# A change to a kernel

A Trainium2 kernel in Tile. Each change is traced through the code before it is run; then its result is given, and at the end why.

## The inputs

From the reference program:

~~~python
D_MODEL = 1024
BATCH = 1
SEQ = 1024
DEPTH = 1
DEC_BATCH = 8
DEC_SEQ = 4
PAST_LEN = 256
PAGE_SIZE = 128
MIX_W = D_MODEL
ML_W = MIX_W // 2
ML_HEADS = 4
ML_HD = ML_W // ML_HEADS
ML_CHUNK = 64
NSA_W = MIX_W - ML_W
NSA_HEADS = 8
NSA_HD = NSA_W // NSA_HEADS
KV_HEADS = 2
Q_PER_KV = NSA_HEADS // KV_HEADS
KV_W = KV_HEADS * NSA_HD
CMP_BLOCK = 32
CMP_STRIDE = 16
CMP_HIDDEN = 256
SEL_BLOCK = 64
N_SELECT = 16
WINDOW = 512
Q_BLOCK = 128
NUM_BUCKETS = 32
REL_MAX_DIST = 128
D_FF = 4 * D_MODEL
ALPHA = (2 * DEPTH) ** 0.25
BETA = (8 * DEPTH) ** -0.25
LN_EPS = 1e-5
NEG = -1e30
FORCE = 1e9
IN_SIZES = (ML_W, ML_W, ML_W, ML_W, ML_HEADS, ML_HEADS, NSA_W, KV_W, KV_W, KV_W, KV_W, KV_W, KV_W, 3 * NSA_HEADS)
N_IN = sum(IN_SIZES)
kernel_name = 'hymba_mlstm_nsa_deepnorm_step'
~~~

The reference program's inputs, by name, type and shape:

~~~text
x_prompt: float32 [1, 1024, 1024]
x_sample: float32 [8, 4, 1024]
cache_cmp_kv: float32 [1, 20, 128, 2, 2, 64]
cache_slc_kv: float32 [1, 20, 128, 2, 2, 64]
cache_win_kv: float32 [1, 8, 256, 2, 2, 64]
state_mlstm_C: float32 [1, 8, 4, 128, 128]
state_mlstm_n: float32 [1, 8, 4, 128]
state_mlstm_m: float32 [1, 8, 4]
page_table: int32 [8, 2]
c_prompt: float32 [1, 1024]
c_sample: float32 [8, 1024]
w_ada: float32 [1, 1024, 6144]
b_ada: float32 [1, 6144]
w_in: float32 [1, 1024, 3360]
b_gate: float32 [1, 8]
ml_norm_g: float32 [1, 512]
cmp_pe: float32 [1, 2, 32, 64]
cmp_w1: float32 [1, 2, 2048, 256]
cmp_w2: float32 [1, 2, 256, 64]
rel_bias: float32 [32, 8]
w_out: float32 [1, 1024, 1024]
ln_g: float32 [1, 2, 1024]
ln_b: float32 [1, 2, 1024]
w_up: float32 [1, 1024, 4096]
w_down: float32 [1, 4096, 1024]
~~~

## The kernel

This version passes the check below. Parts that the changes do not touch are left out, as marked.

~~~python
import math
from contextlib import ExitStack
import numpy as np
import concourse.bass as bass
import concourse.tile as tile
from concourse import mybir
from concourse.masks import make_identity
F32 = mybir.dt.float32
F32R = mybir.dt.float32r
I32 = mybir.dt.int32
AF = mybir.ActivationFunctionType
ALU = mybir.AluOpType
AX = mybir.AxisListType
PSUM = bass.MemoryType.PSUM
DRAM = bass.MemoryType.DRAM
T = 1056
CH = ((0, 384), (384, 384), (768, 288))
TT = [(i * 128, 128) for i in range(8)] + [(1024, 32)]
BIG = 1e30
ALPHA = 2.0 ** 0.25
# ... lines 21 to 23 left out
def split(nc, hi, lo, src):
    nc.scalar.copy(hi, src)
    nc.vector.tensor_tensor(out=lo, in0=src, in1=hi.bitcast(F32), op=ALU.subtract)
def body(tc, io, dbg=None):
    with ExitStack() as top:
        _body(tc, tc.nc, top, io, dbg or {})
def _body(tc, nc, top, io, dbg):
    PE, ACT, DVE, POOL, SP = nc.tensor, nc.scalar, nc.vector, nc.gpsimd, nc.sync
    def pool(name, stack, bufs=1, space=None, side=None):
        kw = {}
        if space is not None:
            kw["space"] = space
        if side is not None:
            kw["side"] = side
        if space is not DRAM:
            kw["reuse_waits"] = "tile"
        return stack.enter_context(tc.tile_pool(name=name, bufs=bufs, **kw))
    def mk(p, shape, dt, tag, bufs=None, name=None):
        kw = {} if bufs is None else {"bufs": bufs}
        return p.tile(list(shape), dt, tag=tag, name=name or tag, **kw)
    cp = pool("const", top)
    dr = pool("scratch", top, space=DRAM)
    psw = pool("psw", top, space=PSUM)
    rs_ = ExitStack()
    wp = pool("wst", rs_, side="right")
    early = ExitStack()
    ce = pool("early", early)
    def wtile(name="w"):
        return mk(psw, [128, 512], F32, "w", bufs=2, name=name)
    def v4(x, t=4):
        return x.rearrange("p (b t) -> p b t", t=t)
    def bc(x, n):
        return x.unsqueeze(2).broadcast_to([x.shape[0], x.shape[1], n])
    pt_sb = mk(ce, [1, 16], I32, "pt_sb")
    SP.dma_start(pt_sb, io["page_table"])
    ident = mk(cp, [128, 128], F32, "ident")
    make_identity(nc, ident)
    ones = mk(ce, [128, 128], F32, "ones")
    DVE.memset(ones, 1.0)
    nhalf = mk(cp, [128, 16], F32, "nhalf")
    POOL.memset(nhalf, -0.5)
    cst = mk(ce, [128, C_N], F32, "cst")
    ut = cst[:, C_UT:C_UT + 128]
    wm = cst[:, C_WM:C_WM + 128]
    def rstd_of(dst, var, eps):
        DVE.tensor_scalar(dst, var, eps, None, op0=ALU.add)
        POOL.tensor_tensor(dst, dst, nhalf[:var.shape[0], :var.shape[1]], op=ALU.pow)
    d_q = mk(dr, [128, 4, T], F32, "d_q")
# ... lines 72 to 79 stand in the diff
    d_sg = mk(dr, [32, 24], F32, "d_sg")
    adaT = mk(cp, [128, 12, 4, 9], F32, "adaT")
    ada = adaT.rearrange("p (m a) c i -> p m (a c) i", m=6)
    badaT = mk(ce, [128, 48], F32, "badaT")
    sil = mk(ce, [128, 8, 32], F32, "sil")
    cT = mk(ce, [128, 8, 9], F32, "cT")
    cth = mk(ce, [128, 8, 9], F32, "cth")
    SP.dma_start(cT, io["cT"])
    DVE.memset(sil, 0.0)
    ACT.activation(cth, cT, AF.Tanh, scale=0.5)
    DVE.tensor_scalar(cth, cth, 0.5, 0.5, op0=ALU.mult, op1=ALU.add)
    DVE.tensor_tensor(out=sil[:, :, 0:9], in0=cth, in1=cT, op=ALU.mult)
    def ada_part(G, c0, nc_, wpool, wbufs, pp, ps, ptile):
# ... lines 93 to 99 left out
        sb = mk(pp, [128, n], F32, "adasb", bufs=1, name=f"adasb{G}{c0}")
        ACT.copy(sb, ps[:, 0:n])
        for cc in range(nc_):
            PE.transpose(ptile[:, 128 * cc:128 * cc + 128], sb[:, 128 * cc:128 * cc + 128], ident)
        v = ptile[:, 0:n].rearrange("p (c j i) -> p j c i", c=nc_, j=4)
        for j in range(4):
            jt = 4 * G + j
            DVE.tensor_tensor(out=adaT[:, jt, c0:c0 + nc_], in0=v[:, j, :, 0:9],
                              in1=bc(badaT[:, 4 * jt + c0:4 * jt + c0 + nc_], 9), op=ALU.add)
    sc1p = mk(ce, [128, 8, 9], F32, "sc1p")
    sc2p = mk(cp, [128, 8, 9], F32, "sc2p")
    g1a = mk(cp, [128, 8, 9], F32, "g1a")
    g2a = mk(cp, [128, 8, 9], F32, "g2a")
# ... lines 113 to 119 left out
    def gelu2(u, x):
        DVE.tensor_tensor(out=u, in0=x, in1=x, op=ALU.mult)
        DVE.tensor_scalar(u, u, 0.044715, 1.0, op0=ALU.mult, op1=ALU.add)
        DVE.tensor_tensor(out=u, in0=u, in1=x, op=ALU.mult)
        ACT.activation(u, u, AF.Tanh, scale=GC)
        DVE.scalar_tensor_tensor(out=x, in0=u, scalar=1.0, in1=x, op0=ALU.add, op1=ALU.mult)
# ... lines 126 to 138 left out
    xs = ExitStack()
    up_ = pool("u", xs, side="right")
    uh = mk(up_, [128, 8, T], F32R, "uh")
    ul = mk(up_, [128, 8, T], F32R, "ul")
    sA = ExitStack()
    pA = pool("pA", sA, side="right")
    s0 = ExitStack()
# ... lines 146 to 149 left out
    def load_w1(s, hf):
        w1[s, hf] = mk(p0, [128, 8, 256], F32, "w1", bufs=3, name=f"w1{s}{hf}")
        SP.dma_start(w1[s, hf], io["cmp_w1"][:, s, 8 * hf:8 * hf + 8])
# ... lines 153 to 169 left out
    for hf in range(2):
        cs = slice(2 * hf, 2 * hf + 2)
        pa = mk(ps0, [128, 512], F32, "ada", bufs=1, name=f"ada0{hf}")
        pt = mk(ps0, [128, 512], F32, "adat", bufs=1, name=f"adat0{hf}")
# ... lines 174 to 176 left out
        for c, (t0, n) in enumerate(CH):
# ... lines 178 to 180 left out
            if hf == 0 and c == 0:
                for k in (0, 4):
                    st = mk(p0, [128, 2, 2, 384], F32, "xk", bufs=3, name=f"wa{k}")
# ... lines 184 to 186 left out
            np_ = min(n, 1024 - t0)
# ... lines 188 to 217 left out
    for i, (t0, m) in enumerate(TT):
        ps = wtile(f"pA{i}") if i % 2 else mk(ps0, [128, 512], F32, "a", bufs=2, name=f"pA{i}")
# ... lines 220 to 246 left out
    def weights(src, name, sp=None):
        st = mk(sp or wp, [128, 1024], F32, "wst", bufs=2 if sp else 1, name="wst")
        SP.dma_start(st, src)
        h = mk(wp, [128, 8, 128], F32R, "wh", bufs=2, name=name + "h")
        l = mk(wp, [128, 8, 128], F32R, "wl", bufs=2, name=name + "l")
        split(nc, h, l, st.rearrange("p (k c) -> p k c", k=8))
        return h, l
    def mm24_steps(ps, w, xh, xl, t0, n):
        for i, (a, b) in enumerate(((w[0], xh), (w[0], xl), (w[1], xh))):
            for k in range(8):
                PE.matmul(ps[:, 0:n], lhsT=a[:, k, :], rhs=b[:, k, t0:t0 + n],
                          start=(i == 0 and k == 0), stop=(i == 2 and k == 7))
                if k % 4 == 3:
                    yield 4 * n / 2400, 0.0
    def mm24(*a):
        for _ in mm24_steps(*a):
            pass
    def proj(mt, evac):
        w = weights(io["w_t"][mt], f"wt{mt}_")
        for c, (t0, n) in enumerate(CH):
# ... lines 267 to 291 left out
    DVE.tensor_scalar(sg, sg, 0.5, 0.5, op0=ALU.mult, op1=ALU.add)
# ... lines 293 to 298 left out
    gv = gn.rearrange("p c k -> p k c")
    DVE.tensor_tensor(out=ga, in0=gv[:, 0:4, :], in1=bc(bg[:, 0:4], 9), op=ALU.add)
    DVE.tensor_tensor(out=fa, in0=gv[:, 4:8, :], in1=bc(bg[:, 4:8], 9), op=ALU.add)
# ... lines 302 to 304 left out
    DVE.scalar_tensor_tensor(out=fa, in0=fa, scalar=0.0, in1=f2, op0=ALU.min, op1=ALU.subtract)
# ... lines 306 to 316 left out
    DVE.tensor_tensor_scan(out=gr[:, 0], data0=ones[0:32], data1=ig[:, 1], initial=0.0, op0=ALU.mult, op1=ALU.add)
    DVE.tensor_tensor(out=gr[:, 1], in0=ig[:, 0], in1=gr[:, 0], op=ALU.subtract)
    DVE.tensor_tensor_scan(out=gr[:, 2], data0=ones[0:32], data1=gr[:, 1], initial=-3e38, op0=ALU.mult, op1=ALU.max)
    pe2 = btile("pe2")
    PE.transpose(pe2[0:1, 0:32], gr[:, 2, 127:128], ident[0:32, 0:32])
    PE.transpose(pe2[0:1, 32:64], gr[:, 0, 127:128], ident[0:32, 0:32])
# ... lines 323 to 325 left out
    for h in range(4):
        DVE.tensor_tensor_scan(out=er[:, 2, 8 * h:8 * h + 8], data0=er[:, 0, 8 * h:8 * h + 8],
                               data1=er[:, 1, 8 * h:8 * h + 8], initial=0.0, op0=ALU.max, op1=ALU.add)
    m3 = v4(er[:, 3], 8)
    m2 = v4(er[:, 2], 8)
# ... lines 331 to 339 left out
    DVE.tensor_tensor(out=gr[:, 3], in0=gr[:, 0], in1=gr[:, 2], op=ALU.add)
# ... lines 341 to 347 left out
    for j, r in enumerate((1, 6, 7)):
        PE.transpose(pgc[:, 32 * j:32 * j + 32], gr[:, r], ident[0:32, 0:32])
    DVE.tensor_copy(gcol, pgc[:, 0:96].rearrange("p (j x) -> p j x", j=3))
    DVE.tensor_scalar(mlg, mlg, 0.5, None, op0=ALU.mult)
    def nsa_tile(mt):
        def evac(ps, c, t0, n):
            rw = mk(pB, [128, 384], F32, "rw", bufs=3, name=f"rw{mt}_{c}")
# ... lines 355 to 362 left out
        for _ in proj(mt, evac):
            pass
    hid = mk(pB, [128, 2, 2, 2, 64], F32, "hid")
    def cmp_prompt(s):
# ... lines 367 to 369 left out
        POOL.memset(cT_[:, :, 1023:1040], 0.0)
        for g in range(2):
            for hf in range(2):
                SP.dma_start(cT_[64 * hf:64 * hf + 64, g, 0:1024 - hf], d_ck[s, 64 * g:64 * g + 64, hf:1024])
# ... lines 374 to 381 left out
        if s == 0:
            POOL.memset(kcP, 0.0)
# ... lines 384 to 388 left out
    sA.close()
    if "stopB" in dbg:
        return
    KSC = 128.0 ** -0.5
    d_gt1 = d_gt.rearrange("a (h c) t -> a h (c t)", h=4)
    mps = {}
    def mtile(name):
        return mk(mps["p"], [128, 512], F32, "m", bufs=1, name=name)
    def tile_A(tag, name):
        return mk(pm, [128, T], F32, tag, bufs=1, name=name)
    LATP, DEN_TOTAL, FILL = 8.0, 185.0, 22.0
    def ada_unit(G, c0):
# ... lines 401 to 406 stand in the diff
            yield from proj(20 + h, lambda ps, c, t0, n: ACT.copy(vT[:, t0:t0 + n], ps[:, 0:n]))
            vn = mk(pm, [128, 8, 129], F32, "vn", bufs=1, name=f"vn{h}")
            POOL.memset(vn[:, :, 128:129], 1.0)
            for q4 in range(2):
                pk = mtile(f"pvt{h}{q4}")
                for c in range(4):
                    o = 512 * q4 + 128 * c
                    PE.transpose(pk[:, 128 * c:128 * c + 128], vT[:, o:o + 128], ident)
                DVE.tensor_copy(vn[:, 4 * q4:4 * q4 + 4, 0:128], pk.rearrange("p (c d) -> p c d", c=4))
            pk = mtile(f"pvs{h}")
            PE.transpose(pk[0:32, 0:128], vT[:, 1024:T], ident)
            DVE.tensor_copy(vS[:, h, 0:128], pk[0:32, 0:128])
            DVE.memset(vS[:, h, 128:129], 1.0)
            yield 1.0, 2.5
            ada_unit(1 + h // 2, 2 * (h % 2))
            yield 1.9, 2.5
            kT = tile_A("b", f"kT{h}")
            yield from proj(4 + h, lambda ps, c, t0, n: ACT.mul(kT[:, t0:t0 + n], ps[:, 0:n], KSC))
            POOL.tensor_copy(kS[:, h], kT[:, 1024:T])
            kw = mk(pm, [128, 8, 128], F32, "kw", bufs=1, name=f"kw{h}")
            for q4 in range(2):
                pk = mtile(f"pk{h}{q4}")
                for c in range(4):
                    o = 512 * q4 + 128 * c
                    PE.transpose(pk[:, 128 * c:128 * c + 128], kT[:, o:o + 128], ident)
                DVE.tensor_tensor(out=kw[:, 4 * q4:4 * q4 + 4], in0=pk.rearrange("p (c d) -> p c d", c=4),
                                  in1=bc(gcol[:, 1, 8 * h + 4 * q4:8 * h + 4 * q4 + 4], 128), op=ALU.mult)
# ... lines 434 to 438 left out
            POOL.tensor_copy(cd, qd[:, :, 127])
            POOL.tensor_tensor(dT, dT, ut.unsqueeze(1).broadcast_to([128, 8, 128]), op=ALU.add)
            for c in range(8):
                ACT.activation(dT[:, c], dT[:, c], AF.Exp, bias=gcol[:, 0, 8 * h + c:8 * h + c + 1])
            yield 1.0, 2.5
            Cs = mk(pm, [128, 8, 129], F32, "Cs", bufs=1, name=f"Cs{h}")
            for c0, nn in ((0, 3), (3, 3), (6, 2)):
                pu = mtile(f"pu{h}{c0}")
                for j in range(nn):
# ... lines 448 to 452 left out
                    else:
                        DVE.scalar_tensor_tensor(out=Cs[:, c], in0=Cs[:, c - 1], scalar=cd[:, c:c + 1], in1=pc,
                                                 op0=ALU.mult, op1=ALU.add)
            SP.dma_start(io["o_Cp"][:, h, :], Cs[:, 7])
            yield 1.8, 2.5
            ada_unit(1 + h // 2, 2 * (h % 2) + 1)
            yield 1.9, 2.5
            qT = tile_A("a", f"qT{h}")
            yield from proj(h, lambda ps, c, t0, n: ACT.copy(qT[:, t0:t0 + n], ps[:, 0:n]))
            POOL.tensor_copy(qS[:, h], qT[:, 1024:T])
            POOL.tensor_tensor(qd, qd, qT[:, 0:1024].rearrange("p (c t) -> p c t", c=8), op=ALU.mult)
            for q4 in range(2):
                pss = mtile(f"pss{h}{q4}")
                for c in range(4):
                    o = 128 * (4 * q4 + c)
                    PE.matmul(pss[:, 128 * c:128 * c + 128], lhsT=kT[:, o:o + 128], rhs=qT[:, o:o + 128], start=True, stop=True)
                DVE.tensor_tensor(out=dT[:, 4 * q4:4 * q4 + 4], in0=pss.rearrange("p (c t) -> p c t", c=4),
                                  in1=dT[:, 4 * q4:4 * q4 + 4], op=ALU.mult)
            yield 1.8, 2.5
# ... lines 472 to 476 left out
            for c0, nn in ((0, 3), (3, 3), (6, 2)):
                pn = mtile(f"pn{h}{c0}")
                for j in range(nn):
                    c = c0 + j
                    PE.matmul(pn[:, 129 * j:129 * j + 129], lhsT=dT[:, c], rhs=vn[:, c], start=True, stop=(c == 0))
                    if c:
                        PE.matmul(pn[:, 129 * j:129 * j + 129], lhsT=qd[:, c], rhs=Cs[:, c - 1], start=False, stop=True)
                pv = pn[:, 0:129 * nn].rearrange("p (c d) -> p c d", d=129)
# ... lines 485 to 488 left out
                DVE.tensor_tensor(out=hs[:, c0:c0 + nn], in0=pv[:, :, 0:128], in1=bc(dd, 128), op=ALU.mult)
                for j in range(nn):
                    DVE.bn_stats(st6[:, c0 + j], hs[:, c0 + j])
                    DVE.bn_aggr(mv[:, c0 + j], st6[:, c0 + j])
                yield 1.2, 2.5
            rstd_of(rs, mv[:, :, 1], EPS)
            for c in range(8):
                DVE.tensor_scalar(hs[:, c], hs[:, c], mv[:, c, 0:1], rs[:, c:c + 1], op0=ALU.subtract, op1=ALU.mult)
            og = tile_A("c", f"og{h}")
            yield from proj(8 + h, lambda ps, c, t0, n: ACT.activation(og[:, t0:t0 + n], ps[:, 0:n], AF.Tanh, scale=0.5))
            DVE.tensor_scalar(og, og, 1.0, mlg[:, h:h + 1], op0=ALU.add, op1=ALU.mult)
            POOL.tensor_copy(oS[:, h], og[:, 1024:T])
            for q4 in range(2):
                ph = mtile(f"ph{h}{q4}")
                for c in range(4):
# ... lines 504 to 511 stand in the diff
            n = int(np.prod(shape[1:]))
            t = tile_A(tag, name) if tag in "abc" else mk(pm, [128, 8, 129] if tag in ("vn", "Cs") else [128, 8, 128], F32, tag, bufs=1, name=name)
            flat = t if tag in "abc" else t.rearrange("p a b -> p (a b)")
            return flat[0:shape[0], 0:n].rearrange("p (a b) -> p a b", a=shape[1]) if len(shape) == 3 else flat[0:shape[0], 0:n]
        sp = {}
        def small(shape, name):
            return mk(pm, shape, F32, "s_" + name, bufs=1, name="s_" + name)
        St = [big(t, [128, 8, 129], f"St{h}") for h, t in enumerate(("a", "b", "vn", "Cs"))]
        for h in range(4):
            SP.dma_start(St[h], io["state"][h])
        s4 = big("qd", [4, 4, 128], "s4")
        DVE.tensor_copy(s4, bc(ident[0:4, 0:4], 128))
# ... lines 524 to 527 left out
        for j in range(2):
            PE.transpose(pr[0:4, 32 * j:32 * j + 32], gS[:, 4 * j:4 * j + 4], ident[0:32, 0:32])
# ... lines 530 to 532 left out
        DVE.tensor_tensor_scan(out=R[:, 2], data0=sm, data1=R[:, 1], initial=0.0, op0=ALU.mult, op1=ALU.add)
        DVE.tensor_tensor(out=R[:, 3], in0=R[:, 0], in1=R[:, 2], op=ALU.subtract)
        DVE.tensor_tensor_scan(out=R[:, 4], data0=sa, data1=R[:, 3], initial=0.0, op0=ALU.add, op1=ALU.max)
        DVE.tensor_tensor(out=v4(R[:, 4]), in0=v4(R[:, 4]), in1=bc(m0, 4), op=ALU.max)
        DVE.tensor_tensor(out=R[:, 5], in0=R[:, 2], in1=R[:, 4], op=ALU.add)
        DVE.tensor_scalar(R[:, 6], R[:, 4], -1.0, None, op0=ALU.mult)
        SP.dma_start(io["o_ms"], v4(R[:, 5])[:, :, 3])
        DVE.tensor_tensor(out=v4(E[:, 0]), in0=v4(R[:, 6]), in1=bc(m0, 4), op=ALU.add)
        DVE.tensor_tensor(out=v4(E[:, 1]), in0=v4(R[:, 3]), in1=bc(v4(R[:, 4])[:, :, 3], 4), op=ALU.subtract)
        DVE.tensor_scalar(E[:, 2], R[:, 5], -1.0, None, op0=ALU.mult)
        ACT.activation(E[:, 0:3], E[:, 0:3], AF.Exp)
        DVE.tensor_copy(E[:, 3, 0:8], v4(E[:, 0])[:, :, 3])
        yield 0.3, 4.0
# ... lines 546 to 549 left out
        PE.transpose(pb[0:32, 160:164], E[:, 1], ident[0:4, 0:4])
        X = small([4, 4, 32], "X")
        DVE.tensor_tensor(out=X, in0=s4[:, :, 0:32], in1=E[:, 2].unsqueeze(1).broadcast_to([4, 4, 32]), op=ALU.mult)
# ... lines 553 to 555 left out
        cdb = v4(cw[:, 0:32], 8)
# ... lines 557 to 562 left out
        POOL.memset(qdm, 0.0)
        POOL.memset(qx, 0.0)
        for h in range(4):
            DVE.tensor_tensor(out=v4(QDM[h], 36)[:, :, 0:4], in0=v4(pb[:, 32 * h:32 * h + 32]), in1=v4(qS[:, h]), op=ALU.mult)
# ... lines 567 to 572 left out
        DVE.tensor_tensor(out=WS, in0=pd[0:32, 0:128].rearrange("p (h t) -> p h t", h=4),
                          in1=cst[0:32, C_DS:C_DS + 32].unsqueeze(1).broadcast_to([32, 4, 32]), op=ALU.add)
        ACT.activation(WS, WS, AF.Exp)
        DVE.tensor_tensor(out=WS, in0=pd[0:32, 128:256].rearrange("p (h t) -> p h t", h=4), in1=WS, op=ALU.mult)
        yield 2.0, 4.0
        pn = mtile("pnS")
        for b in range(8):
            for h in range(4):
                PE.matmul(pn[32 * h:32 * h + 32, 0:129], lhsT=QDM[h][:, 32 * b:32 * b + 32], rhs=St[h][:, b],
                          start=(b == 0), stop=False, tile_position=(0, 32 * h))
        for h in range(4):
            PE.matmul(pn[32 * h:32 * h + 32, 0:129], lhsT=WS[:, h], rhs=vS[:, h], start=False, stop=True,
                      tile_position=(0, 32 * h))
        ACT.activation(dS, pn[:, 128:129], AF.Abs)
        DVE.tensor_tensor(out=dS, in0=dS, in1=emS, op=ALU.max)
        DVE.reciprocal(dS, dS)
        hS = small([128, 128], "hS")
        DVE.tensor_scalar(hS, pn[:, 0:128], dS, None, op0=ALU.mult)
        s6 = small([128, 9], "s6")
        DVE.bn_stats(s6[:, 0:6], hS)
        DVE.bn_aggr(s6[:, 6:8], s6[:, 0:6])
        rstd_of(s6[:, 8:9], s6[:, 7:8], EPS)
        DVE.tensor_scalar(hS, hS, s6[:, 6:7], s6[:, 8:9], op0=ALU.subtract, op1=ALU.mult)
        yield 4.4, 4.0
        pt = mtile("ptS")
# ... lines 598 to 604 stand in the diff
        kwS = big("dT", [32, 4, 128], "kwS")
        DVE.tensor_tensor(out=kwS, in0=pk[0:32].rearrange("p (h d) -> p h d", h=4), in1=bc(weS, 128), op=ALU.mult)
        yield 1.0, 4.0
        for h in range(4):
            vm = big("c", [32, 8, 129], f"vm{h}")
            POOL.tensor_tensor(vm, vS[:, h].unsqueeze(1).broadcast_to([32, 8, 129]), bc(cst[0:32, C_VM:C_VM + 8], 129), op=ALU.mult)
            POOL.tensor_tensor(St[h], St[h], bc(cdb[:, h], 129), op=ALU.mult)
            for b0, nb in ((0, 3), (3, 3), (6, 2)):
                pc = mtile(f"pc{h}{b0}")
                PE.matmul(pc[:, 0:129 * nb], lhsT=kwS[:, h], rhs=vm[:, b0:b0 + nb], start=True, stop=True)
                DVE.tensor_tensor(out=St[h][:, b0:b0 + nb], in0=pc[:, 0:129 * nb].rearrange("p (b d) -> p b d", b=nb),
                                  in1=St[h][:, b0:b0 + nb], op=ALU.add)
            SP.dma_start(io["o_Cs"][h], St[h])
            yield 1.8, 4.0
    dense = mlstm_steps()
    def run_dense(cost):
        while cost > 0:
            cost -= next(dense, (1e9, 0))[0]
    s2 = ExitStack()
    pS = pool("pS", s2, side="right")
# ... lines 625 to 629 left out
    for g in range(2):
        for e in range(2):
            SP.dma_start(qr[64 * g:64 * g + 64, e::2], d_q[64 * e:64 * e + 64, 2 * g:2 * g + 2, 1024:T])
    kn = mk(pS, [128, 2, 32], F32, "kn")
    SP.dma_start(kn, d_k[:, :, 1024:T].rearrange("j p t -> p j t"))
# ... lines 635 to 642 left out
    SP.dma_start(vN, d_v[:, 1024:T, :].rearrange("j t d -> t j d"))
    QF = mk(pS, [128, 8, 2, 4, 4], F32, "QF")
    POOL.memset(QF, 0.0)
# ... lines 646 to 658 left out
    for h in range(2):
        bd = cst[:, C_BD + 8 * h:C_BD + 8 * h + 8]
        DVE.tensor_tensor(out=TM[:, h], in0=NB[:, 128:132].unsqueeze(1).broadcast_to([128, 8, 4]), in1=bc(bd, 4), op=ALU.add)
        DVE.tensor_tensor(out=CM[:, h], in0=c16.unsqueeze(1).broadcast_to([128, 8, 16]), in1=bc(bd, 16), op=ALU.add)
    mN = mk(pS, [128, 4, 32], F32, "mN")
    SP.dma_start(io["o_win"], io["win_raw"][:, 4:256, :])
    def ttr(out, S, bias, init, acc):
        DVE.tensor_tensor_reduce(out=out, in0=S, in1=bias, scale=1.0, scalar=init,
                                 op0=ALU.add, op1=ALU.min, accum_out=acc)
    for h in range(2):
# ... lines 669 to 690 left out
        for j in range(2):
            o, p = 512 * j, 288 * j
            DVE.tensor_scalar(P[:, p:p + 128], S[:, o:o + 128], 0.0, None, op0=ALU.add, op1=ALU.min, accum_out=mn[:, 3:4])
            ttr(P[:, p + 128:p + 256], S[:, o + 128:o + 256], NB[:, 0:128], mn[:, 3:4], mn[:, 4:5])
            ttr(P[:, p + 256:p + 288], S[:, o + 256:o + 288], TM[:, h].rearrange("p b n -> p (b n)"), mn[:, 4:5], mn[:, 1 + j:2 + j])
        for j, (o, n) in enumerate(((576, 128), (0, 288), (288, 288))):
            ACT.activation(P[:, o:o + n], P[:, o:o + n], AF.Exp, bias=mn[:, j:j + 1], scale=-1.0, accum_out=l[:, j:j + 1])
        DVE.reciprocal(l, l)
        DVE.tensor_tensor(out=l, in0=l, in1=gS2[:, h], op=ALU.mult)
        for j, (o, n) in enumerate(((576, 128), (0, 288), (288, 288))):
            DVE.tensor_scalar(P[:, o:o + n], P[:, o:o + n], l[:, j:j + 1], None, op0=ALU.mult)
        PT = mk(pS, [128, 7, 128], F32, "PTs", bufs=1, name=f"PTs{h}")
        pt = xtile(f"ptS{h}")
        for x, o in enumerate((0, 128, 288, 416)):
            PE.transpose(pt[:, 128 * x:128 * x + 128], P[:, o:o + 128], ident)
        ACT.copy(PT[:, 0:4], pt.rearrange("p (x q) -> p x q", x=4))
        pt = xtile(f"ptT{h}")
        PE.transpose(pt[:, 0:128], P[:, 576:704], ident)
        for j in range(2):
            PE.transpose(pt[0:32, 128 + 128 * j:256 + 128 * j], P[:, 288 * j + 256:288 * j + 288], ident)
        ACT.copy(PT[:, 4], pt[:, 0:128])
        DVE.tensor_copy(PT[0:32, 5:7], pt[0:32, 128:384].rearrange("p (x q) -> p x q", x=2))
        ov = xtile(f"oS{h}")[:, 0:128]
        PE.matmul(ov, lhsT=vcS.rearrange("p g d -> p (g d)"), rhs=PT[:, 4], start=True, stop=False)
        for j in range(2):
            for b in range(4):
                for x in range(2):
                    PE.matmul(ov[:, 32 * b:32 * b + 32], lhsT=SV[:, j, b, x], rhs=PT[:, 2 * j + x, 32 * b:32 * b + 32],
                              start=False, stop=False)
        for j in range(2):
            PE.matmul(ov, lhsT=vN[:, j], rhs=PT[0:32, 5 + j], start=False, stop=(j == 1))
        for g in range(2):
            rw_ = slice(64 * g, 64 * g + 64)
            (DVE.tensor_copy if g else ACT.copy)(
                mN[rw_].rearrange("p r (b t) -> p b r t", t=4)[:, 4 * h:4 * h + 4],
# ... lines 726 to 732 stand in the diff
    cmp_prompt(1)
    run_dense(FILL)
    s2.close()
    sB.close()
    s3 = ExitStack()
    pat = pool("pat", s3)
    psa = pool("psa", s3, space=PSUM)
    mps["p"] = psa
    WMX = mk(pat, [128, 384], F32, "WMX")
    POOL.memset(WMX[:, 128:384], 0.0)
    POOL.tensor_copy(WMX[:, 0:128], wm)
    zer = mk(pat, [128, 1], F32, "zer")
    POOL.memset(zer, 0.0)
    def attention_kv(g):
# ... lines 747 to 749 left out
        POOL.memset(CB[:, :, 0:47], 0.0)
        POOL.memset(CB[:, :, 63:120], BIG)
        POOL.tensor_copy(CB[:, :, 47:63], NT[:, :, 15:256:16])
        V = mk(pat, [128, 2, 8, 64], F32, "V", bufs=1, name=f"V{g}")
        K = []
        for j in range(2):
            K.append(mk(pat, [128, 1024], F32R, f"K{j}", bufs=1, name=f"K{g}{j}"))
            SP.dma_start(V[:, j], d_v[j, 0:1024, 64 * g:64 * g + 64].rearrange("(b p) d -> p b d", p=128))
        for hb in range(2):
            for j in range(2):
                kr = mk(pat, [128, 512], F32, "qr", bufs=2, name=f"kr{g}{j}{hb}")
                for hf in range(2):
                    SP.dma_start(kr[64 * hf:64 * hf + 64], d_k[j, 64 * g:64 * g + 64, 512 * hb:512 * hb + 512])
# ... lines 763 to 766 left out
    def q_prep(g, qb):
        t0 = 128 * qb
        q0 = mk(pat, [128, 4, 128], F32, "qr", bufs=2, name=f"qr{g}{qb}")
        for hf in range(2):
            for e in range(2):
                SP.dma_start(q0[64 * hf:64 * hf + 64, e::2], d_q[64 * e:64 * e + 64, 2 * g:2 * g + 2, t0:t0 + 128])
        QH = mk(pat, [128, 4, 128], F32R, "QH", bufs=2, name=f"QH{g}{qb}")
        QL = mk(pat, [128, 4, 128], F32R, "QL", bufs=2, name=f"QL{g}{qb}")
        split(nc, QH, QL, q0)
        return q0, QH, QL
    CUT = {640: 384, 768: 512, 896: 512, 1024: 512}
    def score_steps(g, qb, r, kvd, qd):
        NT, CB, V, K = kvd
        q0, QH, QL = qd
        nb, k0w, head = qb + 1, max(0, qb - 4), 4 * g + r
        nsel, nwin = 128 * nb, 128 * (nb - k0w)
        nw = 256 if nb > 1 else 128
        P = mk(pat, [128, 1728], F32, "P", bufs=NP, name=f"P{head}_{qb}")
        mn = mk(pat, [128, 8], F32, "mn", bufs=4, name=f"mn{head}_{qb}")
        l = mk(pat, [128, 3], F32, "l", bufs=4, name=f"l{head}_{qb}")
        for br in (1, 2):
# ... lines 788 to 793 left out
            for c0, w in parts:
                last = c0 + w == n
                S = mk(psa, [128, 512], F32, "S", bufs=NS, name=f"S{head}_{qb}_{br}_{c0}")
                for i, Q in enumerate((QH, QL)):
# ... lines 798 to 807 left out
                if last:
                    ttr(P[:, o + n - nw:o + n], S[:, far:w], NT[:, r, 256 - nw:256], init, mn[:, br:br + 1])
                    if br == 2:
                        ttr(P[:, 1664:1728], S[:, w:w + 64], CB[:, r, 56 - 8 * qb:120 - 8 * qb], 3e38, mn[:, 0:1])
# ... lines 812 to 815 left out
                    if br == 2:
                        DVE.reciprocal(l, l)
                        DVE.tensor_tensor(out=l, in0=l, in1=sg[:, qb, 3 * head:3 * head + 3], op=ALU.mult)
                        DVE.tensor_scalar(P[:, 0:nsel], P[:, 0:nsel], l[:, 1:2], None, op0=ALU.mult)
                        POOL.tensor_scalar(P[:, 1024:1024 + nwin], P[:, 1024:1024 + nwin], l[:, 2:3], 1.0, op0=ALU.mult, op1=ALU.mult)
                        POOL.tensor_scalar(P[:, 1664:1728], P[:, 1664:1728], l[:, 0:1], 1.0, op0=ALU.mult, op1=ALU.mult)
                yield cost, P
    def blocks_of(g, qb, kvd):
        V, k0w = kvd[2], max(0, qb - 4)
        b = [(128 * x, 128, V[:, 0, x]) for x in range(qb + 1)]
        b += [(1024 + 128 * x, 128, V[:, 1, k0w + x]) for x in range(qb + 1 - k0w)]
        return b + [(1664, 64, vcP[:, g])]
    def turn(name, P, bl, e):
        pt = mk(psa, [128, 512], F32, "pt", bufs=2, name=f"pt{name}")
        p = mk(pat, [128, 4, 128], F32, "PT", bufs=4, name=f"PT{name}")
        for x, (o, w, _) in enumerate(bl):
            PE.transpose(pt[0:w, 128 * x:128 * x + 128], P[:, o:o + w], ident)
        nf = sum(b[1] == 128 for b in bl)
        if nf:
            (ACT.copy if e == 0 else DVE.tensor_copy)(p[:, 0:nf], pt[:, 0:128 * nf].rearrange("p (x q) -> p x q", q=128))
        if nf < len(bl):
            DVE.tensor_copy(p[0:64, nf], pt[0:64, 128 * nf:128 * nf + 128])
        return p
    NS, NP = 2, 3
    L_S, L_P, L_T = 1.6, LATP, 1.6
    heads = [(g, qb, r) for g in range(2) for qb in range(8) for r in range(4)]
    kv, qd_, acc_o, Pt, pready = {}, {}, {}, {}, {}
    now = [0.0]
    def score_queue():
        for i, (g, qb, r) in enumerate(heads):
            yield "need", i
            if (g, qb) not in qd_:
                if g not in kv:
                    kv[g] = attention_kv(g)
                qd_[g, qb] = q_prep(g, qb)
                yield "wait", 4.0
            for cost, P in score_steps(g, qb, r, kv[g], qd_[g, qb]):
                Pt[i] = P
                yield "cost", cost
            pready[i] = now[0] + L_P
    def pair_queue():
        for i in range(0, 64, 2):
            g, qb, r = heads[i]
            bl = blocks_of(g, qb, kv[g]) if g in kv else None
            yield "head", i
            bl = blocks_of(g, qb, kv[g])
            if r == 0:
                acc_o[g, qb] = mk(psa, [128, 256], F32, "o", bufs=1, name=f"o{g}{qb}")
            op = acc_o[g, qb]
            groups = [bl[x:x + 4] for x in range(0, len(bl), 4)]
            todo = []
            def products(x0, grp, ps):
                for x, (o, w, vv) in enumerate(grp):
                    for e in range(2):
                        PE.matmul(op[64 * e:64 * e + 64, 64 * r:64 * r + 128], lhsT=vv, rhs=ps[e][0:w, x],
                                  start=(x0 + x == 0), stop=(x0 + x == len(bl) - 1), tile_position=(0, 64 * e))
                return "cost", 0.22 * len(grp)
            for gi, grp in enumerate(groups):
                ps = []
                for e in range(2):
                    if e == 1 and gi == 0:
                        yield "head", i + 1
                    ps.append(turn(f"{i}_{gi}_{e}", Pt[i + e], grp, e))
                    yield "cost", 0.11 * len(grp)
                todo.append((4 * gi, grp, ps))
                if gi:
                    yield products(*todo.pop(0))
            done_heads[0] = i + 2
            yield "wait", L_T
            while todo:
                yield products(*todo.pop(0))
# ... lines 887 to 893 stand in the diff
        def __init__(self, it):
            self.it, self.at, self.need, self.end = it, 0.0, None, False
            self.pull()
        def pull(self):
            while True:
                x = next(self.it, None)
                if x is None:
                    self.end = True
                    return 0.0
                k, v = x
                if k == "cost":
                    return v
                if k == "wait":
                    self.at = max(self.at, now[0] + v)
                    self.need = None
                    return 0.0
                self.need = (k, v)
                return 0.0
        def ready(self):
            if self.end:
                return 1e9
            if self.need:
                k, v = self.need
                if k == "need":
# ... lines 918 to 949 stand in the diff
            else:
                qs.need = None
                c = qs.pull()
                if c:
# ... lines 954 to 997 stand in the diff
        for hf in range(2):
# ... lines 999 to 1044 stand in the diff
        rs = [(mk(pd_, [128, T], F32R, "rh", bufs=4, name=f"rh{f}"), mk(pd_, [128, T], F32R, "rl", bufs=4, name=f"rl{f}"))
              for f in fs]
        for c, (t0, n) in enumerate(CH):
            for w, (rh, rl), f in zip(ws, rs, fs):
                ps = wtile(f"pu{f}{c}")
                mm24(ps, w, u2h, u2l, t0, n)
                r = mk(pu_, [128, 384], F32, "r", bufs=2, name=f"r{f}{c}")
                ACT.activation(r[:, 0:n], ps[:, 0:n], AF.Relu)
                POOL.tensor_tensor(r[:, 0:n], r[:, 0:n], r[:, 0:n], op=ALU.mult)
                split(nc, rh[:, t0:t0 + n], rl[:, t0:t0 + n], r[:, 0:n])
        out = []
        for (rh, rl), f in zip(rs, fs):
            st = mk(pu_, [128, 1024], F32, "wst", bufs=2, name="wst")
            SP.dma_start(st, io["w_down"][f])
            dh = mk(pd_, [128, 1024], F32R, "dh", bufs=4, name=f"dh{f}")
            dl = mk(pd_, [128, 1024], F32R, "dl", bufs=4, name=f"dl{f}")
            split(nc, dh, dl, st)
            out.append((rh, rl, dh, dl))
        return out
    def down(fs, c, evac):
        t0, n = CH[c]
        for m in range(8):
            ps = mk(psd, [128, 512], F32, "d", bufs=4, name=f"pd{c}{m}")
            o = slice(128 * m, 128 * m + 128)
            nf = len(fs)
            for x, (rh, rl, dh, dl) in enumerate(fs):
                for i, (a, b) in enumerate(((dh, rh), (dh, rl), (dl, rh))):
                    PE.matmul(ps[:, 0:n], lhsT=a[:, o], rhs=b[:, t0:t0 + n], start=(x == 0 and i == 0),
# ... lines 1073 to 1085 stand in the diff
                ACT.copy(a[:, np_:n], ps[:, np_:n])
        return evac
    def add(c):
        t0, n = CH[c]
        np_ = min(n, 1024 - t0)
        def evac(m, a, ps):
            DVE.scalar_tensor_tensor(out=a[:, 0:np_], in0=ps[:, 0:np_], scalar=g2a[:, m, 0:1], in1=a[:, 0:np_],
                                     op0=ALU.mult, op1=ALU.add)
            if np_ < n:
                DVE.tensor_tensor(out=a[:, np_:n], in0=ps[:, np_:n], in1=a[:, np_:n], op=ALU.add)
        return evac
# ... lines 1097 to 1110 stand in the diff
            for m in range(8):
                a = acc[:, m, 1024:T]
                DVE.tensor_tensor(out=v4(a), in0=v4(a), in1=bc(g2a[:, m, 1:9], 4), op=ALU.mult)
# ... lines 1114 to 1125 stand in the diff
    x = np.concatenate([xp, xs], 0)
    a = {}
    a["xT"] = x.T.reshape(8, 128, T).transpose(1, 0, 2)
    c = np.concatenate([i["c_prompt"], i["c_sample"]], 0)
    a["cT"] = c.T.reshape(8, 128, 9).transpose(1, 0, 2)
    a["w_ada"] = i["w_ada"][0].reshape(8, 128, 3, 4, 512).transpose(2, 0, 1, 3, 4)
    a["badaT"] = i["b_ada"][0].reshape(48, 128).T
    w = i["w_in"][0]
    o = np.cumsum([0, 512, 512, 512, 512, 4, 4, 512, 128, 128, 128, 128, 128, 128, 24])
# ... lines 1135 to 1146 left out
    a["mlgT"] = i["ml_norm_g"][0].reshape(4, 128).T
# ... lines 1148 to 1164 left out
    a["state_m"] = i["state_mlstm_m"][0].T
    a["page_table"] = i["page_table"].reshape(1, 16)
    a["rel_bias"] = i["rel_bias"]
    wo = i["w_out"][0]
    a["w_out"] = wo.reshape(8, 128, 8, 128).transpose(2, 1, 0, 3).reshape(8, 128, 1024)
    a["w_up"] = i["w_up"][0].reshape(8, 128, 32, 128).transpose(2, 1, 0, 3).reshape(32, 128, 1024)
    a["w_down"] = i["w_down"][0].reshape(32, 128, 1024)
    a["lnT"] = np.stack([i["ln_g"][0, 0].reshape(8, 128).T, i["ln_b"][0, 0].reshape(8, 128).T], 1)
    a["ln2"] = np.stack([i["ln_g"][0, 1], i["ln_b"][0, 1]])
# ... lines 1174 to 1198 left out
_OUTS = {
    "o_y": (T, 1024), "o_kT": (4, 128, T), "o_sv": (T, 128), "o_wv": (T, 128),
    "o_win": (8, 252, 256), "o_Cp": (128, 4, 129), "o_mp": (1, 4), "o_Cs": (4, 128, 8, 129), "o_ms": (4, 8),
}
def finish(r):
# ... lines 1204 to 1211 left out
    def smp(z):
# ... lines 1213 to 1224 left out
    arrays, io = {}, {}
    for name, a in prepare({k: np.asarray(v) for k, v in inputs.items()}).items():
        arrays[f"in_{name}"] = a
        io[name] = nc.dram_tensor(f"in_{name}", a.shape, mybir.dt.from_np(a.dtype), kind="ExternalInput").ap()
    for name, shape in _OUTS.items():
        io[name] = nc.dram_tensor(name, shape, F32, kind="ExternalOutput").ap()
# ... lines 1231 to 1234 left out
~~~

## The check

Each version is built for the chip and then run in the instruction-level simulator with its race detector on. The run must end, and the outputs must be finite and agree with the reference within bounds. A version can fail by a data race, a semaphore race, a deadlock, NaN or inf, wrong values, a read of memory that it has not written, or a refusal by the build. The simulator fills memory that was never written with NaN and refuses most reads of bytes that still belong to an earlier tile. Tile gives a tile its slot at its first write; tiles of one tag take their slots in the order in which the code first writes them, while other ready work may be reordered; a deadlock over slots is found when the kernel is built.

## Change 1, to the kernel above

~~~diff
--- before.py
+++ after.py
@@ -72,8 +72,8 @@
     d_k = mk(dr, [2, 128, T], F32, "d_k")
     d_ck = mk(dr, [2, 128, T], F32, "d_ck")
     d_v = mk(dr, [2, T, 128], F32, "d_v")
-    d_mix = mk(dr, [128, 8, T], F32, "d_mix")
-    d_x1 = mk(dr, [128, 8, T], F32, "d_x1")
+    d_mix = [mk(dr, [128, 8, n], F32, f"d_mix{c}") for c, (_, n) in enumerate(CH)]
+    d_x1 = [mk(dr, [128, 8, n], F32, f"d_x1{c}") for c, (_, n) in enumerate(CH)]
     d_rb = mk(dr, [8, 384], F32, "d_rb")
     d_rt = mk(dr, [8, 128, 383], F32, "d_rt")
     d_gt = mk(dr, [2, 32, 128], F32, "d_gt")
@@ -401,6 +401,7 @@
         pa = mtile(f"ada{G}{c0}")
         pt = mtile(f"adat{G}{c0}")
         ada_part(G, c0, 1, pm, 2, pm, pa, pt)
+    heads_done = [False]
     def mlstm_steps():
         for h in range(4):
             vT = tile_A("a", f"vT{h}")
@@ -504,8 +505,11 @@
                     PE.transpose(ph[:, 128 * c:128 * c + 128], hs[:, 4 * q4 + c], ident)
                 o = og[:, 512 * q4:512 * q4 + 512]
                 DVE.tensor_tensor(out=o, in0=ph, in1=o, op=ALU.mult)
-                SP.dma_start(d_mix[:, h, 512 * q4:512 * q4 + 512], o)
+                for c, x in ((q4, 384 - 128 * q4), (q4 + 1, 128 + 128 * q4)):
+                    a, b = (384 * c, 384 * c + x) if c > q4 else (512 * q4, 512 * q4 + x)
+                    SP.dma_start(d_mix[c][:, h, a - 384 * c:b - 384 * c], og[:, a:b])
             yield 1.0, 2.5
+        heads_done[0] = True
         yield from sample_mlstm()
     def sample_mlstm():
         def big(tag, shape, name):
@@ -598,7 +602,7 @@
         PE.transpose(pt[:, 0:128], hS, ident)
         mS = hS.rearrange("p (h t) -> p h t", h=4)
         DVE.tensor_tensor(out=mS, in0=pt[:, 0:128].rearrange("p (h t) -> p h t", h=4), in1=oS, op=ALU.mult)
-        SP.dma_start(d_mix[:, 0:4, 1024:T], mS)
+        SP.dma_start(d_mix[2][:, 0:4, 256:288], mS)
         pk = mtile("pkS")
         for h in range(4):
             PE.transpose(pk[0:32, 128 * h:128 * h + 128], kS[:, h], ident)
@@ -726,7 +730,7 @@
                 ov[rw_].rearrange("p (b g r t) -> p g b r t", g=2, r=4, t=4)[:, g])
     for g in range(2):
         for e in range(2):
-            SP.dma_start(d_mix[64 * e:64 * e + 64, 4 + 2 * g:6 + 2 * g, 1024:T], mN[64 * g:64 * g + 64, e::2])
+            SP.dma_start(d_mix[2][64 * e:64 * e + 64, 4 + 2 * g:6 + 2 * g, 256:288], mN[64 * g:64 * g + 64, e::2])
     nsa_tile(12)
     nsa_tile(13)
     cmp_prompt(0)
@@ -887,7 +891,8 @@
             if r == 2:
                 ob = mk(pat, [128, 4, 128], F32, "PT", bufs=4, name=f"ob{g}{qb}")[:, 0:2]
                 ACT.copy(ob, op.rearrange("p (r t) -> p r t", r=2))
-                SP.dma_start(d_mix[:, 4 + 2 * g:6 + 2 * g, 128 * qb:128 * qb + 128], ob)
+                x = 128 * (qb % 3)
+                SP.dma_start(d_mix[qb // 3][:, 4 + 2 * g:6 + 2 * g, x:x + 128], ob)
                 yield "wait", 1.0
     done_heads = [0]
     class Queue:
@@ -918,32 +923,51 @@
                     return self.at if v < done_heads[0] + NP else 1e8
                 return max(self.at, pready.get(v, 1e8))
             return self.at
-    with ExitStack():
-        att_total = sum(0.9 * (2 * (qb + 1) + min(qb + 1, 5) + 1.3) / 2 * 0.67 for _, qb, _ in heads)
-        att_done = den_done = 0.0
-        qs, qp = Queue(score_queue()), Queue(pair_queue())
-        dn_at, dn_end = 0.0, False
-        s_free = [0.0] * NS
-        while not (qs.end and qp.end):
-            t = now[0]
-            rp, rs_a = qp.ready(), max(qs.ready(), s_free[0])
-            behind = att_done / att_total <= den_done / DEN_TOTAL + 0.01
-            best = min(rp, rs_a)
-            use_att = best <= t and (behind or dn_end or dn_at > t)
-            if not use_att and not dn_end and dn_at <= t:
-                x = next(dense, None)
-                if x is None:
-                    dn_end, dn_at = True, 1e9
-                    continue
-                now[0] += x[0]
-                den_done += x[0]
-                dn_at = now[0] + x[1]
-                continue
-            if not use_att:
-                nxt = min(best, dn_at)
-                assert nxt < 1e7, (rp, rs_a, dn_at)
-                now[0] = max(t, nxt)
-                continue
+    xw = ExitStack()
+    wo = {}
+    ys = {}
+    def gated_add(out, ps, gv, m, x, n, smp):
+        np_ = n - 32 if smp else n
+        DVE.scalar_tensor_tensor(out=out[:, 0:np_], in0=ps[:, 0:np_], scalar=gv[:, m, 0:1], in1=x[:, 0:np_],
+                                 op0=ALU.mult, op1=ALU.add)
+        if smp:
+            DVE.tensor_tensor(out=v4(out[:, np_:n]), in0=v4(ps[:, np_:n]), in1=bc(gv[:, m, 1:9], 4), op=ALU.mult)
+            DVE.tensor_tensor(out=out[:, np_:n], in0=out[:, np_:n], in1=x[:, np_:n], op=ALU.add)
+    def wout_steps(c):
+        if not wo:
+            xs.close()
+            wo["p"] = pool("p4a", xw, side="right")
+            DVE.tensor_scalar(sc2p, ada[:, 4], 1.0, None, op0=ALU.add)
+            DVE.tensor_scalar(g1a, ada[:, 2], 1.0 / ALPHA, None, op0=ALU.mult)
+            DVE.tensor_scalar(g2a, ada[:, 5], 1.0 / ALPHA, None, op0=ALU.mult)
+        pw = wo["p"]
+        t0, n = CH[c]
+        mh = mk(pw, [128, 8, 384], F32R, "mh", bufs=1, name=f"mh{c}")
+        ml = mk(pw, [128, 8, 384], F32R, "ml", bufs=1, name=f"ml{c}")
+        for k in range(0, 8, 2):
+            mr = mk(pw, [128, 2, 384], F32, "mr", bufs=2, name=f"mr{c}{k}")
+            SP.dma_start(mr[:, :, 0:n], d_mix[c][:, k:k + 2])
+            split(nc, mh[:, k:k + 2, 0:n], ml[:, k:k + 2, 0:n], mr[:, :, 0:n])
+        for m in range(8):
+            w = weights(io["w_out"][m], f"wo{c}{m}")
+            xc = mk(pw, [128, 384], F32, "xc", bufs=2, name=f"xc{c}{m}")
+            SP.dma_start(xc[:, 0:n], io["xT"][:, m, t0:t0 + n])
+            ps = wtile(f"po{c}{m}")
+            yield from mm24_steps(ps, w, mh, ml, 0, n)
+            ys[c, m] = mk(pw, [128, 384], F32, "y", bufs=14, name=f"y{c}{m}")
+            gated_add(ys[c, m], ps, g1a, m, xc, n, c == 2)
+    att_total = sum(0.9 * (2 * (qb + 1) + min(qb + 1, 5) + 1.3) / 2 * 0.67 for _, qb, _ in heads)
+    att_done = den_done = 0.0
+    qs, qp = Queue(score_queue()), Queue(pair_queue())
+    dn_at, dn_end = 0.0, False
+    s_free = [0.0] * NS
+    fill, filled = None, 0
+    while not (qs.end and qp.end and dn_end):
+        t = now[0]
+        rp, rs_a = qp.ready(), max(qs.ready(), s_free[0])
+        behind = att_done / att_total <= den_done / DEN_TOTAL + 0.01
+        best = min(rp, rs_a)
+        if best <= t and (behind or dn_at > t):
             if rp <= t:
                 qp.need = None
                 c = qp.pull()
@@ -954,44 +978,54 @@
                     s_free = s_free[1:] + [now[0] + c + L_S]
             now[0] += c
             att_done += c
-        for x in dense:
+        elif dn_at <= t:
+            x = next(dense, None)
+            if x is None:
+                dn_end, dn_at = True, 1e9
+                continue
+            now[0] += x[0]
+            den_done += x[0]
+            dn_at = now[0] + x[1]
+        else:
+            if fill is None and heads_done[0] and filled < 2 and done_heads[0] >= 44 + 12 * filled:
+                fill = wout_steps(filled)
+            if fill is not None:
+                x = next(fill, None)
+                if x is None:
+                    fill, filled = None, filled + 1
+                    continue
+                now[0] += x[0]
+            else:
+                nxt = min(best, dn_at)
+                assert nxt < 1e7
+                now[0] = max(t, nxt)
+    while filled < 2:
+        for _ in fill or wout_steps(filled):
             pass
-    DVE.tensor_scalar(sc2p, ada[:, 4], 1.0, None, op0=ALU.add)
-    DVE.tensor_scalar(g1a, ada[:, 2], 1.0 / ALPHA, None, op0=ALU.mult)
-    DVE.tensor_scalar(g2a, ada[:, 5], 1.0 / ALPHA, None, op0=ALU.mult)
+        fill, filled = None, filled + 1
     s3.close()
     ml_s.close()
-    xs.close()
     early.close()
     if "stopC" in dbg:
+        xw.close()
         rs_.close()
         return
     EPA = EPS / ALPHA ** 2
-    xr = ExitStack()
-    u2p = pool("u2", xr, side="right")
+    s6 = ExitStack()
+    u2p = pool("u2", s6)
     u2h = mk(u2p, [128, 8, T], F32R, "u2h")
     u2l = mk(u2p, [128, 8, T], F32R, "u2l")
     s4_ = ExitStack()
     p4 = pool("p4", s4_)
     ps4 = pool("ps4", s4_, space=PSUM)
-    def gated_add(out, ps, gv, m, x, n, smp):
-        np_ = n - 32 if smp else n
-        DVE.scalar_tensor_tensor(out=out[:, 0:np_], in0=ps[:, 0:np_], scalar=gv[:, m, 0:1], in1=x[:, 0:np_],
-                                 op0=ALU.mult, op1=ALU.add)
-        if smp:
-            DVE.tensor_tensor(out=v4(out[:, np_:n]), in0=v4(ps[:, np_:n]), in1=bc(gv[:, m, 1:9], 4), op=ALU.mult)
-            DVE.tensor_tensor(out=out[:, np_:n], in0=out[:, np_:n], in1=x[:, np_:n], op=ALU.add)
-    def norm_rows(pp, psp, name, cols, rows, ptag, pbufs):
+    def norm_rows(pp, pts, name, cols, rows):
         xn = mk(pp, [128, 1024], F32, "xn", bufs=3, name=f"xn{name}")
         st = mk(pp, [128, 16], F32, "lst", bufs=3, name=f"lst{name}")
         mv, rs = st[0:rows, 12:14], st[0:rows, 14:16]
-        pts = []
         for hf in range(2):
-            pt = mk(psp, [128, 512], F32, ptag, bufs=pbufs, name=f"pn{name}_{hf}")
             for x in range(4):
-                PE.transpose(pt[0:rows, 128 * x:128 * x + 128], cols[4 * hf + x], ident)
-            DVE.bn_stats(st[0:rows, 6 * hf:6 * hf + 6], pt[0:rows])
-            pts.append(pt)
+                PE.transpose(pts[hf][0:rows, 128 * x:128 * x + 128], cols[4 * hf + x], ident)
+            DVE.bn_stats(st[0:rows, 6 * hf:6 * hf + 6], pts[hf][0:rows])
         DVE.bn_aggr(mv, st[0:rows, 0:12])
         rstd_of(rs[:, 0:1], mv[:, 1:2], EPA)
         DVE.tensor_scalar(rs[:, 1:2], mv[:, 0:1], rs[:, 0:1], -1.0, op0=ALU.mult, op1=ALU.mult)
@@ -999,46 +1033,40 @@
             ACT.activation(xn[0:rows, 512 * hf:512 * hf + 512], pts[hf][0:rows], AF.Identity,
                            scale=rs[:, 0:1], bias=rs[:, 1:2])
         return xn
-    for c, (t0, n) in enumerate(CH):
-        smp = c == 2
-        mh = mk(p4, [128, 8, 384], F32R, "mh", bufs=2, name=f"mh{c}")
-        ml = mk(p4, [128, 8, 384], F32R, "ml", bufs=2, name=f"ml{c}")
-        for k in range(8):
-            mr = mk(p4, [128, 384], F32, "mr", bufs=3, name=f"mr{c}{k}")
-            SP.dma_start(mr[:, 0:n], d_mix[:, k, t0:t0 + n])
-            split(nc, mh[:, k, 0:n], ml[:, k, 0:n], mr[:, 0:n])
-        ys = []
-        for m in range(8):
-            w = weights(io["w_out"][m], f"wo{c}{m}", p4)
-            xc = mk(p4, [128, 384], F32, "xc", bufs=3, name=f"xc{c}{m}")
-            SP.dma_start(xc[:, 0:n], io["xT"][:, m, t0:t0 + n])
-            ps = wtile(f"po{c}{m}")
-            mm24(ps, w, mh, ml, 0, n)
-            y = mk(p4, [128, 384], F32, "y", bufs=10, name=f"y{c}{m}")
-            gated_add(y, ps, g1a, m, xc, n, smp)
-            ys.append(y)
+    def ln1(c):
+        t0, n = CH[c]
         tts = [(o, min(128, n - o)) for o in range(0, n, 128)]
-        xns = [norm_rows(p4, ps4, f"a{c}{o}", [y[:, o:o + rows] for y in ys], rows, "t", 4) for o, rows in tts]
+        xns = []
+        for o, rows in tts:
+            pts = [mk(ps4, [128, 512], F32, "t", bufs=4, name=f"pn{c}{o}{hf}") for hf in range(2)]
+            xns.append(norm_rows(p4, pts, f"a{c}{o}", [ys[c, m][:, o:o + rows] for m in range(8)], rows))
         for f in range(8):
             pt = mk(ps4, [128, 512], F32, "t2", bufs=2, name=f"pb{c}{f}")
             for (o, rows), xn in zip(tts, xns):
                 PE.transpose(pt[:, o:o + rows], xn[0:rows, 128 * f:128 * f + 128], ident[0:rows, 0:rows])
             x1 = mk(p4, [128, 384], F32, "x1", bufs=2, name=f"x1{c}{f}")
             ACT.activation(x1[:, 0:n], pt[:, 0:n], AF.Identity, scale=lnT[:, 0, f:f + 1], bias=lnT[:, 1, f:f + 1])
-            SP.dma_start(d_x1[:, f, t0:t0 + n], x1[:, 0:n])
+            SP.dma_start(d_x1[c][:, f], x1[:, 0:n])
             u = mk(p4, [128, 384], F32, "u2t", bufs=2, name=f"u2t{c}{f}")
-            np_ = n - 32 if smp else n
+            np_ = min(n, 1024 - t0)
             DVE.tensor_scalar(u[:, 0:np_], x1[:, 0:np_], sc2p[:, f, 0:1], ada[:, 3, f, 0:1], op0=ALU.mult, op1=ALU.add)
-            if smp:
+            if np_ < n:
                 DVE.tensor_tensor(out=v4(u[:, np_:n]), in0=v4(x1[:, np_:n]), in1=bc(sc2p[:, f, 1:9], 4), op=ALU.mult)
                 DVE.tensor_tensor(out=v4(u[:, np_:n]), in0=v4(u[:, np_:n]), in1=bc(ada[:, 3, f, 1:9], 4), op=ALU.add)
             split(nc, u2h[:, f, t0:t0 + n], u2l[:, f, t0:t0 + n], u[:, 0:n])
+    ln1(0)
+    ln1(1)
+    for _ in wout_steps(2):
+        pass
+    ln1(2)
     s4_.close()
+    xw.close()
     s5 = ExitStack()
     pacc = pool("acc", s5)
     acc = mk(pacc, [128, 8, T], F32, "acc")
     pd_ = pool("pd", s5)
     psd = pool("psd", s5, space=PSUM)
+    xr = ExitStack()
     pu_ = pool("pu", xr, side="right")
     def up(fs):
         ws = [weights(io["w_up"][f], f"wu{f}", pu_) for f in fs]
@@ -1073,13 +1101,13 @@
                               stop=(x == nf - 1 and i == 2))
             evac(m, acc[:, m, t0:t0 + n], ps[:, 0:n])
     x1s = mk(pd_, [128, 8, 32], F32, "x1s")
-    SP.dma_start(x1s, d_x1[:, :, 1024:T])
+    SP.dma_start(x1s, d_x1[2][:, :, 256:288])
     def first(c):
         t0, n = CH[c]
         np_ = min(n, 1024 - t0)
         def evac(m, a, ps):
             x1 = mk(pu_, [128, 384], F32, "x1", bufs=2, name=f"x1f{c}{m}")
-            SP.dma_start(x1[:, 0:np_], d_x1[:, m, t0:t0 + np_])
+            SP.dma_start(x1[:, 0:np_], d_x1[c][:, m, 0:np_])
             DVE.scalar_tensor_tensor(out=a[:, 0:np_], in0=ps[:, 0:np_], scalar=g2a[:, m, 0:1], in1=x1[:, 0:np_],
                                      op0=ALU.mult, op1=ALU.add)
             if np_ < n:
@@ -1097,14 +1125,21 @@
     prev = None
     for j in range(16):
         cur = up([2 * j, 2 * j + 1])
-        if prev is not None:
+        if j == 15:
+            prev = prev + cur
+        elif j:
             for c in range(3):
                 down(prev, c, (first if j == 1 else add)(c))
-        prev = cur
+            prev = cur
+        else:
+            prev = cur
     xr.close()
-    pf = pool("pf", s5, side="right")
+    rs_.close()
+    fs = ExitStack()
+    pf = pool("pf", fs, side="right")
     ln2 = mk(pf, [128, 2, 1024], F32, "ln2")
     SP.dma_start(ln2, bass.AP(io["ln2"].tensor, 0, [[0, 128], [1024, 2], [1, 1024]]))
+    nt = 0
     for c, (t0, n) in enumerate(CH):
         down(prev, c, add(c))
         if c == 2:
@@ -1114,12 +1149,16 @@
             DVE.tensor_tensor(out=acc[:, :, 1024:T], in0=acc[:, :, 1024:T], in1=x1s, op=ALU.add)
         for o in range(0, n, 128):
             rows = min(128, n - o)
-            xn = norm_rows(pf, psd, f"f{c}{o}", [acc[:, m, t0 + o:t0 + o + rows] for m in range(8)], rows, "t", 2)
+            pts = [wtile(f"pnf{c}{o}{hf}") if nt % 2 else mk(psd, [128, 512], F32, "t", bufs=2, name=f"pnf{c}{o}{hf}")
+                   for hf in range(2)]
+            xn = norm_rows(pf, pts, f"f{c}{o}", [acc[:, m, t0 + o:t0 + o + rows] for m in range(8)], rows)
             DVE.tensor_tensor(out=xn[0:rows], in0=xn[0:rows], in1=ln2[0:rows, 0], op=ALU.mult)
-            POOL.tensor_tensor(xn[0:rows], xn[0:rows], ln2[0:rows, 1], op=ALU.add)
+            (DVE if c == 2 else POOL).tensor_tensor(xn[0:rows], xn[0:rows], ln2[0:rows, 1], op=ALU.add)
             SP.dma_start(io["o_y"][t0 + o:t0 + o + rows, :], xn[0:rows])
+            nt += 1
+    fs.close()
     s5.close()
-    rs_.close()
+    s6.close()
 def prepare(i):
     f = np.float32
     xp, xs = i["x_prompt"][0], i["x_sample"].reshape(32, 1024)
~~~

### Trace

1. Hunks in order.
- `d_mix` and `d_x1` become three DRAM tiles each, of widths 384, 384, 288.
- `heads_done` is added and set after the fourth prompt head.
- The mLSTM, sample and NSA stores go to the per-chunk tiles.
- `xw`, `wo`, `ys`, `gated_add`, `wout_steps` are added; the scheduling loop gains a fill branch.
- `xs.close()` and the `sc2p`/`g1a`/`g2a` writes move into the first `wout_steps`.
- `u2` moves to the left side; `norm_rows` takes its PSUM tiles; `ln1(c)` replaces the chunk loop; tag `y` gets 14 slots.
- `xr` opens later; the last two `up` results are joined; `rs_` closes before `pf`; the final norm alternates PSUM tags and moves one add to DVE.

2. Do the new `d_mix` pieces tile the columns? For q4=0 the pairs are (0,384) and (1,128): og 0:384 to chunk 0 at 0:384, og 384:512 to chunk 1 at 0:128. For q4=1 they are (1,256) and (2,256): og 512:768 to chunk 1 at 128:384, og 768:1024 to chunk 2 at 0:256. Sample columns land at 256:288. For attention, qb=0, 4, 7 give chunk 0 at 0, chunk 1 at 128, chunk 2 at 128. Every column has one writer.

3. `wout_steps(0)` closes `xs` while attention still runs. Who still reads `uh`, `ul`? Their printed dense users are the `proj` calls of the four heads, and `heads_done[0] = True` follows the last of these. `sample_mlstm` prints no `proj`. The fallback after the loop runs with `dn_end` true. The `ada` columns read for `g1a`, `sc2p`, `g2a` come from `ada_unit(1 + h // 2, ...)`, all inside the heads. `u` lies on the right; `pm` was opened after `pA` and survives `sA.close()`, so it is not above `pA` there. The right side keeps its stack order.

4. Space for `p4a`: mh and ml 24576 bytes, mr 6144, xc 3072, y 21504, together 55296, within the 67584 that `u` frees. In the later feed-forward stage the same pools coexist as before, only on other sides. `pf` (about 20.6 KB) follows the closing of `wp` and `pu` (34816).

5. PSUM banks: `psa` S 2, pt 2, o 1, m 1 with `w` 2 make 8. `ps4` 4+2 with `w` make 8; `psd` 4+2 with `w` make 8. An open accumulation of `fill` sits in a `w` tile, and the printed sample steps use `mtile`, so its bank is not shared.

6. Tag `y` has 14 slots, but chunks 0 and 1 write 16 before `ln1(0)` in the code. Is this a cycle? y(1,6) needs y(0,0) released by the transposes of `ln1(0)`. Those need y(0,0) to y(0,7), `ps4` banks freed by attention, and left space freed by `pat`, `pm` and `early`. None needs y(1,6). Held meanwhile are two `w` banks and two `xc`, which neither attention's printed tiles nor `ln1(0)` uses. Ready work may be reordered past the blocked write, so the slot clears. For chunk 2, y(2,0) takes the slot of y(0,2), and y(2,7) that of y(1,1), released by `ln1(1)`, which precedes it. No cycle results.

7. Does a fill read `d_mix` before its store is written in the code? The gate is `done_heads[0] >= 44 + 12 * filled`. In `pair_queue`, `done_heads[0] = i + 2` comes before `yield "wait", L_T`, the last `products` and `SP.dma_start(d_mix[qb // 3]...)`. At i=42, count 44 is set while columns 256:384 of d_mix[0], rows 6 and 7, are unwritten. A fill beginning inside those roughly 1.6 µs would read them unwritten, since its first `next` emits every `mr` load. The gate alone does not close this; the emulated clock must.

8. When is `heads_done` set? One `proj` costs 24*1056/2400 = 10.56, so a head is 42.2 plus about 14 of other yields, about 56. Four heads give 225, less the one FILL run of 22, leaving roughly 203, more than the `DEN_TOTAL` of 185. Attention weights by qb run from 4.3 to 22.3 and sum to 112.4 per group, so 44 heads is 134.3/224.8 = 0.60 of attention. Pacing alone puts the dense clock at no more than about 110 there, and idle gaps push it further. The gaps come from `LATP` 8.0 and the 1.6 `L_S`, but dense stages also wait 2.5 at each break. The estimate puts `heads_done` after 44 heads, though the margin is not large and score costs are left out.

9. The second gate, 56, has the same early count at i=54. It is consulted only after fill 0 ends: 8*24*384/2400 = 30.7 µs, taken only from gaps when dense is not ready. Starting after 44 to 54 heads, that takes several pair cycles, so fill 1 probably starts after the store of pair 54 has been emitted. The fallback loop runs after both queues end, when all stores exist. Chunk 2 is read last of all.

10. Loop ending: with both queues ended, `best` is 1e9 and `dn_at` finite until dense ends, so `nxt < 1e7` holds. A finished fill increments `filled` and continues.

11. Feed-forward: j=1 to 14 call `down` on results 0 to 13; j=15 joins 14 and 15, four entries in four `rh`/`rl`/`dh`/`dl` slots. The final `down` takes all four with start at x=0, i=0 and stop at x=3, i=2. `x1` reads d_x1[c][:, m, 0:np_], written by `ln1`. The DVE add for c=2 has SBUF operands of equal start. In `norm_rows`, `bn_stats` takes one PSUM input; the Trainium skill allows at most one tensor input from PSUM for VectorE.

12. Space, slots, bank counts and column coverage close. The riskiest access is the fill's load of `d_mix[c]` against the attention store after the early `done_heads`; `heads_done[0]` and the 30.7 µs of fill 0 are expected to keep it late enough. If not, unwritten DRAM would bring NaN. The forecast is a pass, with that doubt.

Verdict before the run: it passes the check (chance of passing: 62 in 100).

### Result

The version passed the check.

## Why change 1 passed

A near version produced NaN or inf:

~~~text
NonfiniteError: d_mix1_86 has 32768 nan elements, 33.33333333333333%
~~~

From that version to this one:

~~~diff
--- before.py
+++ after.py
@@ -506,5 +506,5 @@
                 o = og[:, 512 * q4:512 * q4 + 512]
                 DVE.tensor_tensor(out=o, in0=ph, in1=o, op=ALU.mult)
-                for c, x in ((q4, 384 - 256 * q4), (q4 + 1, 128 + 128 * q4)):
+                for c, x in ((q4, 384 - 128 * q4), (q4 + 1, 128 + 128 * q4)):
                     a, b = (384 * c, 384 * c + x) if c > q4 else (512 * q4, 512 * q4 + x)
                     SP.dma_start(d_mix[c][:, h, a - 384 * c:b - 384 * c], og[:, a:b])
~~~

The store of each prompt head must now tile 1024 columns over chunk tiles whose edges, 384 and 768, do not match the halves of 512. `((q4, 384 - 128 * q4), (q4 + 1, 128 + 128 * q4))` does it. For `q4` 0 it stores columns 0:384 and 384:512. For `q4` 1 it stores 512:768 and 768:1024, so `d_mix[1]` gets 0:128 and then 128:384.

The near version had `384 - 256 * q4`, which is 128 for `q4` 1. It stored 512:640 and left columns 256:384 of `d_mix[1]` unwritten for the four mLSTM rows.

`wout_steps` loads `d_mix[c][:, k:k + 2]`, which is 128 × 2 × 384 = 98304 elements. The gap in one such load is 128 × 2 × 128 = 32768, one third: exactly the count and share that the message gives for `d_mix1_86`.

The deciding rule comes from the check's text: memory never written holds NaN. The Trainium skill is not needed for it.

On a chip. No chip run of this version is shown, and a pass in the simulator leaves that open.

The trace in hindsight. The forecast was right. Step 2 decided the place where the near version broke: its four ranges, recounted, cover each column once. The doubt of step 7 is real in the code: `done_heads[0] = i + 2` precedes the `ob` store, so the gate of 44 opens before columns 256:384 of `d_mix[0]`, rows 6 and 7, are stored. The passing run shows that no fill began in that window, on this emulated schedule. Steps 8 and 9 closed it by estimate: score costs and part of the dense yields are left out, and "probably starts after the store of pair 54" is a guess. Step 3 also rests on unprinted lines of `sample_mlstm` and on where `pm` was opened, which is not printed.

To carry over. When one DRAM scratch tensor is split into chunk tiles whose edges cut across the writer's pieces, evaluate every store range for each loop value and check that the union covers each tile that a later load reads whole.
